# A change to a kernel

A Trainium2 kernel in raw Bass. Each change is traced through the code before it is run; then its result is given, and at the end why.

## The inputs

From the reference program:

~~~python
D_MODEL = 2048
BATCH = 1
SEQ = 256
DEPTH = 2
N_MIXERS = 2
N_HEADS = 16
HEAD_DIM = D_MODEL // N_HEADS
ATTN_WIDTH = N_HEADS * HEAD_DIM
MOBA_BLOCK = 256
MOBA_TOPK = 3
Q_CHUNK = 8
ROPE_THETA = 10000.0
CONV_WIDTH = D_MODEL
CONV_K = 31
RMS_EPS = 1e-6
LN_EPS = 1e-5
NEG = -1e30
N_ATTN_LAYERS = (DEPTH + 1) // 2
N_CONV_LAYERS = DEPTH // 2
kernel_name = "hybrid_moba_conformer_sandwich"
_drawn_inputs = setup_inputs
def setup_inputs(seed: int = 0) -> dict:
    key = jax.random.key(seed)
    ks = jax.random.split(key, 16)
    f32 = jnp.float32
    nrm = lambda k, shape, scale: jax.random.normal(k, shape, f32) * scale
    return {
        "x": nrm(ks[0], (BATCH, SEQ, D_MODEL), 1.0),
        "pre_norm_g": 1.0 + nrm(ks[1], (DEPTH, D_MODEL), 0.05),
        "post_norm_g": 1.0 + nrm(ks[2], (DEPTH, D_MODEL), 0.05),
        "attn_w_in": nrm(ks[3], (N_ATTN_LAYERS, D_MODEL, 4 * ATTN_WIDTH), D_MODEL ** -0.5),
        "attn_w_out": nrm(ks[4], (N_ATTN_LAYERS, ATTN_WIDTH, D_MODEL), ATTN_WIDTH ** -0.5),
        "conv_w_in": nrm(ks[5], (N_CONV_LAYERS, D_MODEL, 3 * CONV_WIDTH), D_MODEL ** -0.5),
        "conv_b_in": nrm(ks[6], (N_CONV_LAYERS, 2 * CONV_WIDTH), 0.02),
        "conv_w_dw": nrm(ks[7], (N_CONV_LAYERS, CONV_K, CONV_WIDTH), CONV_K ** -0.5),
        "conv_b_dw": nrm(ks[8], (N_CONV_LAYERS, CONV_WIDTH), 0.02),
        "conv_ln_g": 1.0 + nrm(ks[9], (N_CONV_LAYERS, CONV_WIDTH), 0.05),
        "conv_ln_b": nrm(ks[10], (N_CONV_LAYERS, CONV_WIDTH), 0.02),
        "conv_w_out": nrm(ks[11], (N_CONV_LAYERS, CONV_WIDTH, D_MODEL), CONV_WIDTH ** -0.5),
        "conv_b_out": nrm(ks[12], (N_CONV_LAYERS, D_MODEL), 0.02),
    }
def setup_inputs(seed=0):
    import zlib
    import numpy as np
    out = dict(_drawn_inputs(seed))
    spreads = {}
    factors = {'conv_b_in': 4.332, 'conv_ln_b': 4.847}
    for name, (base, spread) in spreads.items():
        noise = np.random.default_rng([zlib.crc32(name.encode()), seed]).standard_normal(out[name].shape)
        drawn = base * np.exp(spread * noise) if base else spread * noise
        out[name] = __import__('jax').numpy.asarray(drawn.astype(out[name].dtype))
    for name, factor in factors.items():
        out[name] = (out[name] * factor).astype(out[name].dtype)
    return out
~~~

## The kernel

This version passes the check below. Parts that the changes do not touch are left out, as marked.

~~~python
import numpy as np
from contextlib import ExitStack
import concourse.bass as bass
from concourse import mybir
P = 128
SEQ = 256
D = 2048
MT = SEQ // P
KT = D // P
NCOL = 512
SL_K = 2
SLICES = KT // SL_K
RING = 4
LOADS = 4
G = 4
NG = D // NCOL
HALF = 64
TAPS = 31
PAD = TAPS - 1
UW = PAD + SEQ
SCALE = float(P) ** -0.5
RMS_EPS = 1e-6
LN_EPS = 1e-5
S_QKVZ = 0
S_OUT0 = S_QKVZ + 4 * NG * SLICES
S_AG = S_OUT0 + NG * SLICES
S_Z = S_AG + 2 * NG * SLICES
S_OUT1 = S_Z + NG * SLICES
V_PRE0, V_PRE1, V_BA, V_BG, V_BDW, V_LNG, V_LNB = range(0, 7 * KT, KT)
NPRE = 2 * KT
NVEC = 5 * KT
ROOT_AT = 27
FINAL_AT = (28, 30)
ROWS_AT = (7, 9, 11, 23)
LEAD = 2
SPLIT_AFTER = ((0,), (1,), (2,), (3,), (4, 5), (6,), (7, 8), (9,))
SQUARES_AFTER = (1, 2, 3, 5)
STAGED = 4
OUT_PARTS = ([slice(c, c + NCOL) for c in range(0, D, NCOL)],
             [slice(0, 768), slice(768, 1408), slice(1408, 1792), slice(1792, D)])
DW_ROWS = TAPS * KT // 4
def build(nc, x, pre_g, post_g, w_in0, w_out0, w_in1, b_in, w_dw, b_dw, ln_g, ln_b, w_out1, b_out,
          rope_cos, rope_sin, identity, causal, out):
    f32, f32r = mybir.dt.float32, mybir.dt.float32r
    ALU, ACT, AX = mybir.AluOpType, mybir.ActivationFunctionType, mybir.AxisListType
    ctx = ExitStack()
    with ctx:
        def sem(name):
            return ctx.enter_context(nc.semaphore(name))
        arena = ctx.enter_context(nc.sbuf_tensor("arena", [P, 207 * 256], f32))
        KB = 1024
        base = nc.sbuf_base - 207 * KB
        def at(name, offset, shape, dt=f32):
            size = 4
            for n in shape[1:]:
                size *= n
            if dt == mybir.dt.bfloat16:
                size //= 2
            assert offset + size <= 207 * KB, name
            return nc.alloc_sbuf_tensor_at(name, shape, dt, offset=base + offset)
        raw = at("raw", 0, [P, LOADS, 4, NCOL])
        w_hi = at("w_hi", 32 * KB, [P, RING, SL_K, NCOL], f32r)
        w_lo = at("w_lo", 48 * KB, [P, RING, SL_K, NCOL], f32r)
        xrow = at("xrow", 64 * KB, [P, MT, D])
        A = 80 * KB
        xT_hi = at("xT_hi", A, [P, KT, SEQ], f32r)
        xT_lo = at("xT_lo", A + 16 * KB, [P, KT, SEQ], f32r)
        gpost0 = at("gpost0", A, [P, D])
        B = 112 * KB
# ... lines 70 to 92 left out
        C = 176 * KB
# ... lines 94 to 103 left out
        vec = at("vec", C + 20 * KB, [P, NPRE + NVEC])
# ... lines 105 to 107 left out
        ident = at("ident", C + 24 * KB + 512, [P, P])
# ... lines 109 to 127 left out
        acc = ctx.enter_context(nc.psum_tensor("acc", [P, 2, MT, NCOL], f32))
        X = [ctx.enter_context(nc.psum_tensor(f"X{i}", [P, NCOL], f32)) for i in range(4)]
        raw_ready = [sem(f"raw_ready{i}") for i in range(LOADS)]
        hi_ready = [sem(f"hi_ready{i}") for i in range(RING)]
        lo_ready = [sem(f"lo_ready{i}") for i in range(RING)]
        w_used = [sem(f"w_used{i}") for i in range(RING)]
        first_hi = [sem(f"first_hi{i}") for i in range(RING)]
        first_lo = [sem(f"first_lo{i}") for i in range(RING)]
        first_used = [sem(f"first_used{i}") for i in range(RING)]
        rows_out = sem("rows_out")
        acc_read = sem("acc_read")
        half_in = [sem("half_in0"), sem("half_in1")]
        x0_in = sem("x0_in")
        x_in = [sem(f"x_in{i}") for i in range(NG)]
        ident_in = sem("ident_in")
        pre_in = sem("pre_in")
        vec_in = sem("vec_in")
        dw_in = sem("dw_in")
        rope_in = sem("rope_in")
        gpost0_in = sem("gpost0_in")
        bcast1_in = sem("bcast1_in")
        vec_T = sem("vec_T")
        vec_ready = sem("vec_ready")
        const_set = sem("const_set")
        xT_done = sem("xT_done")
        xhi_ready = sem("xhi_ready")
        xlo_ready = sem("xlo_ready")
# ... lines 155 to 199 left out
        def cols(w):
            return w.rearrange("(t p) n -> p t n", p=P)
        def rounds(first, it, per, s):
            in_loop = first == S_AG and not isinstance(it, int)
            shift = RING if in_loop or first + s >= S_AG + RING else 0
            return it * (per // RING) + (first + s - shift) // RING + 1
        def apart(first, it, s):
            return first == S_AG and isinstance(it, int) and it == 0 and s < RING
        def hi_of(first, it, s):
            return w_first[s][0][:] if apart(first, it, s) else w_hi[:, s % RING]
        def lo_of(first, it, s):
            return w_first[s][1][:] if apart(first, it, s) else w_lo[:, s % RING]
        def units(h, m):
            return SLICES + (RING * m + h + 1 if h < RING else RING + h + 1)
        def loaded(first, it, per, s):
            n = it * (per // 2 // LOADS) + (first + s) // 2 // LOADS + 1
            if first == S_AG:
                return 16 * n + 16 * (n - S_AG // 2 // LOADS)
            return 16 * n + (16 * ((S_Z - S_AG) // 2 // LOADS) if first > S_AG else 0)
        @block.sync
        def _(sp):
            def load(first, it, per, j, w, col):
                u = first // 2 + j
                slot = u % LOADS
                if first or not isinstance(it, int) or it or j >= LOADS:
                    for i in (0, 1):
                        sp.wait_ge(lo_ready[(2 * u + i) % RING],
                                   rounds(first - 2 * LOADS, it, per, 2 * j + i))
                kg = j % 4
                sp.dma_start(raw[:, slot], cols(w)[:, 4 * kg:4 * kg + 4, bass.ds(col, NCOL)]
                             ).then_inc(raw_ready[slot], 16)
            xv = x.rearrange("b (m p) n -> p (b m) n", p=P)
            c = slice(0, SEQ)
            sp.dma_start(xrow[:, :, c], xv[:, :, c]).then_inc(x0_in, 16)
            sp.dma_start(ident[:], identity).then_inc(ident_in, 16)
            wv = cols(w_in0[0])
            def half_load(n, half, done):
                k = 2 * SL_K * n + SL_K * half
                sp.dma_start(raw[:, n, half * SL_K:(half + 1) * SL_K], wv[:, k:k + SL_K, 0:NCOL]).then_inc(done, 16)
            half_load(0, 0, half_in[0])
            c = slice(SEQ, NCOL)
            sp.dma_start(xrow[:, :, c], xv[:, :, c]).then_inc(x_in[0], 16)
            half_load(0, 1, raw_ready[0])
            for n in range(1, NG):
                c = slice(n * NCOL, (n + 1) * NCOL)
                sp.dma_start(xrow[:, :, c], xv[:, :, c]).then_inc(x_in[n], 16)
                if n == 1:
                    half_load(1, 0, half_in[1])
                    half_load(1, 1, raw_ready[1])
                else:
                    load(S_QKVZ, 0, 32, n, w_in0[0], 0)
            for v, rows, src in ((V_BA, 2 * KT, b_in), (V_BDW, KT, b_dw), (V_LNG, KT, ln_g), (V_LNB, KT, ln_b)):
                sp.dma_start(vec_rows[v - NPRE:v - NPRE + rows, :], src.rearrange("l (t c) -> (l t) c", c=P)
                             ).then_inc(vec_in, 16)
            sp.dma_start(cos_t[:], rope_cos).then_inc(rope_in, 16)
            sp.dma_start(sin_t[:], rope_sin).then_inc(rope_in, 16)
            sp.dma_start(mask[:], causal).then_inc(rope_in, 16)
            sp.dma_start(dw_rows[:], w_dw[0].rearrange("k (t c) -> (k t) c", c=P)
                         .rearrange("(q r) c -> r q c", r=DW_ROWS)).then_inc(dw_in, 16)
            for j in range(4, 16):
                load(S_QKVZ, 0, 32, j, w_in0[0], (j // 4) * D)
            with sp.Fori(1, NG) as g:
                for j in range(16):
                    load(S_QKVZ, g, 32, j, w_in0[0], g * NCOL + (j // 4) * D)
            for j in range(16):
                load(S_OUT0, 0, 32, j, w_out0[0], (j // 4) * NCOL)
                if j == 3:
                    sp.wait_ge(w_used[RING - 1], rounds(S_OUT0, 0, 0, -1))
                    sp.dma_start(gpost0[:], post_g[0:1].to_broadcast([P, D])).then_inc(gpost0_in, 16)
            def pair_load(i, j):
                    u = S_AG // 2 + j
                    for r in (0, 1):
                        old = 2 * j + r - 2 * LOADS
                        if not isinstance(i, int):
                            sp.wait_ge(lo_ready[old % RING], rounds(S_AG, i, 16, old))
                        elif 0 <= old < RING:
                            sp.wait_ge(first_lo[old], 1)
                        else:
                            sp.wait_ge(lo_ready[old % RING], rounds(S_AG - 2 * LOADS, 0, 16, 2 * j + r))
                    kg = j % 4
                    for e in (0, 1):
                        sp.dma_start(raw[:, u % LOADS, :, e * SEQ:(e + 1) * SEQ],
                                     cols(w_in1[0])[:, 4 * kg:4 * kg + 4,
                                                    bass.ds(i * NCOL + (j // 4) * SEQ + e * D, SEQ)]
                                     ).then_inc(raw_ready[u % LOADS], 16)
            for j in range(8):
                pair_load(0, j)
# ... lines 287 to 292 left out
            for j in range(16):
                load(S_OUT1, 0, 32, j, w_out1[0], (j // 4) * NCOL)
                if j == 5:
                    sp.wait_ge(fT_done, NG)
                    sp.dma_start(gpost1[:], post_g[1:2].to_broadcast([P, D])).then_inc(bcast1_in, 16)
                    sp.dma_start(bout[:], b_out[0:1].to_broadcast([P, D])).then_inc(bcast1_in, 16)
            ov = out.rearrange("b (m p) n -> p (b m) n", p=P)
            n = 0
            for m in range(MT):
                for c in OUT_PARTS[m]:
                    n += 1
                    sp.wait_ge(o_ready, n)
                    sp.dma_start(ov[:, m, c], xrow[:, m, c]).then_inc(stored, 16)
            sp.wait_ge(stored, 16 * n)
        @block.tensor
        def _(pe):
            def row_products(first, s, m, hi, lo):
                par = ((first + s) // SLICES) % 2
                a, rows = acc[:, par, m], slice(m * P, (m + 1) * P)
                wh, wl = hi_of(first, 0, s), lo_of(first, 0, s)
                for i in range(SL_K):
                    k = SL_K * (s % SLICES) + i
                    nc.tensor.matmul(a, hi[:, k, rows], wh[:, i], start=(k == 0), stop=False)
                    nc.tensor.matmul(a, hi[:, k, rows], wl[:, i], start=False, stop=False)
                    last = nc.tensor.matmul(a, lo[:, k, rows], wh[:, i], start=False, stop=(k == KT - 1))
                return last
            def slice_products(first, it, per, s, hi, lo):
                slot = s % RING
                par = ((first + s) // SLICES) % 2
                pe.wait_ge(lo_ready[slot], rounds(first, it, per, s))
                order = [(i, m) for i in range(SL_K) for m in range(MT)]
                for n, (i, m) in enumerate(order):
# ... lines 325 to 329 left out
                    last = nc.tensor.matmul(a, lo[:, k, rows], w_hi[:, slot, i], start=False,
                                            stop=(k == KT - 1))
                last.then_inc(w_used[slot], 1)
            def pair_T(rows, bank, tile):
                for i in range(2):
                    for m in range(MT):
                        last = nc.tensor.transpose(bank[:, i * SEQ + m * P:i * SEQ + (m + 1) * P],
                                                   rows[:, m, (tile + i) * P:(tile + i + 1) * P], ident[:])
                return last
            def row_T(h, m):
                pe.wait_ge(x1_ready[m], h + 1)
                for i in range(2):
                    last = nc.tensor.transpose(X[h % 4][:, i * SEQ + m * P:i * SEQ + (m + 1) * P],
                                               xrow[:, m, (2 * h + i) * P:(2 * h + i + 1) * P], ident[:])
                last.then_inc(xT_done, 1)
            def acc_free(b):
                o = b - 2
                if 0 <= o < 32:
                    pe.wait_ge(rows_out, o + 1)
                if 16 <= o < 20:
                    pe.wait_ge(acc_read, o - 15)
                if o >= 32:
                    pe.wait_ge(y_ready, MT * (o - 31))
            def input_T(layer, h):
                if layer == 0:
                    if h == 0:
                        pe.wait_ge(x0_in, 16)
                    elif h == 1 or h % 2 == 0:
                        pe.wait_ge(x_in[h // 2], 16)
                    if h == 3:
                        pe.wait_ge(vec_ready, 1)
                    if h >= 4:
                        pe.wait_ge(xlo_ready, h - 3)
                else:
                    for m in range(MT):
                        pe.wait_ge(x1_ready[m], h + 1)
                    pe.wait_ge(xlo_ready, units(h - 4, 1))
                pair_T(xrow, X[h % 4], 2 * h).then_inc(xT_done, 1)
            def staged_products(h):
                slot = h % RING
                n = h + 1
                passes = [(xT_hi, w_hi, ((xhi_ready, n), (hi_ready[slot], rounds(S_QKVZ, 0, 0, h)))),
                          (xT_lo, w_hi, ((xlo_ready, n),)),
                          (xT_hi, w_lo, ((lo_ready[slot], rounds(S_QKVZ, 0, 0, h)),))]
                for p, (xs, ws, needs) in enumerate(passes):
                    for which, count in needs:
                        pe.wait_ge(which, count)
                    for i in range(SL_K):
                        k = SL_K * h + i
                        for m in range(MT):
                            last = nc.tensor.matmul(acc[:, 0, m], xs[:, k, m * P:(m + 1) * P],
                                                    ws[:, slot, i], start=(k == 0 and p == 0), stop=False)
                last.then_inc(w_used[slot], 1)
            def first_block():
                for h in range(SLICES):
                    if h < STAGED:
                        staged_products(h)
                    else:
                        pe.wait_ge(xlo_ready, h + 1)
                        slice_products(S_QKVZ, 0, 32, h, xT_hi, xT_lo)
                    if h + 2 < SLICES:
                        input_T(0, h + 2)
            def keep_clock(n):
                for _ in range(n):
                    nc.tensor.matmul(acc[:, 0, 0], idle[:, 0:P], idle[:], start=True, stop=True)
            pe.wait_ge(const_set, 2)
            keep_clock(6)
            pe.wait_ge(ident_in, 16)
            input_T(0, 0)
            pe.wait_ge(pre_in, 16)
            nc.tensor.transpose(X[3][:, 0:NPRE], pre_rows[:], ident[0:NPRE, 0:NPRE]).then_inc(vec_T, 1)
            keep_clock(5)
            input_T(0, 1)
            first_block()
            def scores(g, h):
                s = X[h]
                nc.tensor.matmul(s[:, P:2 * P], qT[:, h, P:SEQ], kT[:, h, 0:P], start=True, stop=True)
                nc.tensor.matmul(s[:, 0:P], qT[:, h, 0:P], kT[:, h, 0:P], start=True, stop=True)
                nc.tensor.matmul(s[:, 2 * P:3 * P], qT[:, h, P:SEQ], kT[:, h, P:SEQ], start=True, stop=True
                                 ).then_inc(s_done, 1)
            def probs_T(g, h):
                pe.wait_ge(p_ready, G * g + h + 1)
                for i in range(3):
                    last = nc.tensor.transpose(X[h][:, i * P:(i + 1) * P], probs[:, h, i * P:(i + 1) * P], ident[:])
                last.then_inc(pT_done, 1)
            def values(g):
                pe.wait_ge(pT_ready, G * (g + 1))
                pe.wait_ge(rows_out, 4 * g + 3)
                for h in range(G):
                    c = slice(h * P, (h + 1) * P)
                    nc.tensor.matmul(X[0][:, c], pT[:, h, 0:P], v_row[:, 0, c], start=True, stop=True)
                    nc.tensor.matmul(X[1][:, c], pT[:, h, P:2 * P], v_row[:, 0, c], start=True, stop=False)
                    last = nc.tensor.matmul(X[1][:, c], pT[:, h, 2 * P:3 * P], v_row[:, 1, c],
                                            start=False, stop=True)
                last.then_inc(pv_done, 1)
            def gated_T(g):
                pe.wait_ge(u_ready, g + 1)
                pair_T(u_row, X[2], 0)
                pair_T(u_row, X[3], 2).then_inc(uT_done, 1)
            def group(g, first):
                for s in range(SLICES if first else 0, 4 * SLICES):
# ... lines 431 to 443 left out
                    if s == 14:
# ... lines 445 to 449 left out
                        pair_T(q_row, X[0], 0)
                        pair_T(q_row, X[1], 2).then_inc(qT_done, 1)
                    if s == 20:
                        pe.wait_ge(rope_step, 6 * g + 6)
                        if not first:
                            pe.wait_ge(ulo_ready, g)
                        pair_T(k_row, X[2], 0)
                        pair_T(k_row, X[3], 2).then_inc(kT_done, 1)
                    if s == 22:
                        pe.wait_ge(qT_ready, g + 1)
# ... lines 460 to 491 left out
            def first_rows(h, m):
                pe.wait_ge(first_lo[h], 1)
                pe.wait_ge(xlo_ready, units(h, m))
                last = row_products(S_AG, h, m, xT_hi, xT_lo)
                if m:
                    last.then_inc(first_used[h], 1)
# ... lines 498 to 518 left out
            def conv_input_pair(h, buf, first):
                pe.wait_ge(rows_out, 20 + h + 1)
                if not first:
                    pe.wait_ge(sig_ready, h)
                pair_T(ag_row[:, buf], X[0], 0)
                pair_T(ag_row[:, buf], X[1], 2).then_inc(agT_done, 1)
            def two_blocks(i, first):
                for s in range(SLICES if first else 0, 2 * SLICES):
                    if s % SLICES == 0:
                        if first:
                            acc_free(20 + s // SLICES)
                        else:
                            pe.wait_ge(rows_out, 20 + 2 * i + s // SLICES - 1)
                    slice_products(S_AG, i, 16, s, xT_hi, xT_lo)
                    if s == 1 and not first:
                        conv_input_pair(2 * i - 1, 1, False)
                    if s == 9:
                        conv_input_pair(2 * i, 0, first)
# ... lines 537 to 539 left out
            def conv_rows(j):
                pe.wait_ge(conv_done, G * (j + 1))
                if j:
                    pe.wait_ge(c_ready, MT * j)
                else:
                    pe.wait_ge(sig_ready, 2 * NG)
                for m in range(MT):
                    for c in range(G):
                        last = nc.tensor.transpose(X[3 - 3 * m][:, c * P:(c + 1) * P],
                                                   cT[:, G * j + c, m * P:(m + 1) * P], ident[:])
                    last.then_inc(cR_done, 1)
            def final_T(n):
                pe.wait_ge(norm_ready, n + 1)
                pe.wait_ge(rows_out, 28 + n + 1)
                if n:
                    pe.wait_ge(silu_ready, n)
                    pe.wait_ge(t_ready, n)
                for b in range(2):
                    pair_T(c_row, X[b], 4 * n + 2 * b)
                    last = pair_T(z_row1, X[2 + b], 4 * n + 2 * b)
                last.then_inc(fT_done, 1)
# ... lines 561 to 579 left out
            def last_products(m):
                for s in range(4 * SLICES - RING, 4 * SLICES):
                    slot = s % RING
                    pe.wait_ge(lo_ready[slot], rounds(S_OUT1, 0, 0, s))
                    for i in range(SL_K):
                        k = SL_K * (s % SLICES) + i
# ... lines 586 to 590 left out
                                                stop=(k == KT - 1))
                return last
            last_products(0).then_inc(row0_done, 1)
            last_products(1).then_inc(row1_done, 1)
        @block.scalar
        def _(act):
            def high(first, it, per, s):
                u = first // 2 + s // 2
                slot = s % RING
                if isinstance(it, int) and first + it == 0 and s in (0, 2):
                    act.wait_ge(half_in[s // 2], 16)
                else:
                    act.wait_ge(raw_ready[u % LOADS], loaded(first, it, per, s))
                half = s % 2
                if apart(first, it, s):
                    nc.scalar.activation(w_first[s][0][:], raw[:, u % LOADS, 2 * half:2 * half + 2], ACT.Copy
                                         ).then_inc(first_hi[s], 1)
                    return
                if first or not isinstance(it, int) or it or s >= RING:
                    act.wait_ge(w_used[slot], rounds(first, it, per, s) - 1)
                nc.scalar.activation(w_hi[:, slot], raw[:, u % LOADS, 2 * half:2 * half + 2], ACT.Copy
                                     ).then_inc(hi_ready[slot], 1)
            def block_rows(first, it, per, s, dst, scale, func=ACT.Copy):
                act.wait_ge(w_used[RING - 1], rounds(first, it, per, s))
                par = ((first + s) // SLICES) % 2
                for m in range(MT):
                    last = nc.scalar.activation(dst[:, m], acc[:, par, m], func, scale=scale[:, m:m + 1])
                last.then_inc(rows_out, 1)
            def row_high(h, m):
                act.wait_ge(xT_done, units(h, m))
                if h == RING - 1:
                    act.wait_ge(acc_read, NG)
                for c in range(2):
                    t = 2 * h + c
                    last = nc.scalar.activation(
                        xT_hi[:, t, m * P:(m + 1) * P], X[h % 4][:, c * SEQ + m * P:c * SEQ + (m + 1) * P], ACT.Copy,
                        scale=vec[:, V_PRE1 + t:V_PRE1 + t + 1])
                last.then_inc(xhi_ready, 1)
            def input_high(layer, n, vcol):
                act.wait_ge(xT_done, units(n, 1) if layer else n + 1)
                for c in range(2):
                    t = 2 * n + c
                    last = nc.scalar.activation(
                        xT_hi[:, t], X[n % 4][:, c * SEQ:(c + 1) * SEQ], ACT.Copy,
                        scale=vec[:, vcol + t:vcol + t + 1])
                last.then_inc(xhi_ready, 1)
            def squares(junk, row, m, n, before):
                if before:
                    act.wait_ge(ssq_ready, before)
                nc.scalar.activation(junk, row, ACT.Square, accum_out=ssq[:, m, n:n + 1]).then_inc(ssq_ready, 1)
            act.dma_start(pre_rows[:], pre_g.rearrange("l (t c) -> (l t) c", c=P)).then_inc(pre_in, 16)
            act.wait_ge(vec_T, 1)
            nc.scalar.activation(vec[:, 0:NPRE], X[3][:, 0:NPRE], ACT.Copy).then_inc(vec_ready, 1)
            act.wait_ge(vec_ready, 1)
            def input_squares(junk, n, m, before):
                squares(junk, xrow[:, m, n * NCOL:(n + 1) * NCOL], m, n, before)
            act.wait_ge(x0_in, 16)
            for h in range(SLICES):
                input_high(0, h, V_PRE0)
                for s in SPLIT_AFTER[h]:
                    high(S_QKVZ, 0, 32, s)
                if h in SQUARES_AFTER:
                    n = SQUARES_AFTER.index(h)
                    act.wait_ge(x_in[n // 2], 16)
                    input_squares(junk0[:], n // 2, n % 2, n)
            for n in range(len(SQUARES_AFTER), SLICES):
                act.wait_ge(x_in[n // 2], 16)
                input_squares(junk0[:], n // 2, n % 2, n)
            def heads_high(g):
                act.wait_ge(uT_done, g + 1)
                for b in range(2):
                    last = nc.scalar.activation(uT_hi[:, bass.ds(g * 4 + 2 * b, 2)], X[2 + b][:], ACT.Copy)
                last.then_inc(uhi_ready, 1)
            def group_end(s, g):
                if s == 3:
                    if not (isinstance(g, int) and g == 0):
                        act.wait_ge(u_ready, g)
                    block_rows(S_QKVZ, g, 32, 31, z_row, rms[0], ACT.Silu)
                if s == 7:
                    heads_high(g)
            def exponentials(g, h, first):
                if h == 0 and not first:
                    act.wait_ge(pT_done, G * g)
                act.wait_ge(negmax_ready, G * g + h + 1)
                for m in range(MT):
                    c = slice(0, P) if m == 0 else slice(P, 3 * P)
                    last = nc.scalar.activation(probs[:, h, c], X[h][:, c], ACT.Exp, bias=neg_max[:, h, m:m + 1],
                                                scale=SCALE, accum_out=row_sum[:, h, m:m + 1])
                last.then_inc(p_ready, 1)
            def group(g, first):
                for s in range(SLICES + LEAD if first else 0, 4 * SLICES):
# ... lines 682 to 684 left out
                    if s == 12 and first:
                        act.wait_ge(vec_T, 2)
                        nc.scalar.activation(vec[:, NPRE:NPRE + NVEC], X[1][:, 0:NVEC], ACT.Copy)
                        nc.scalar.activation(taps[:], X[0][:, 0:TAPS * KT], ACT.Copy).then_inc(vec_ready, 1)
                    if s == 11:
                        if first:
# ... lines 691 to 713 left out
            def out0_squares(n):
                for m in range(MT):
                    if n == NG - 1 and m == 0:
                        act.wait_ge(row0_done, 1)
                    else:
                        act.wait_ge(w_used[RING - 1], rounds(S_OUT0, 0, 0, 8 * n + 7))
                    squares(junk1[:], acc[:, n % 2, m], m, n, 8 + MT * n + m)
                    if n == NG - 1 and m == 0:
                        row_high(0, 0)
                        row_high(1, 0)
                act.wait_ge(ssq_ready, 8 + MT * (n + 1))
                act.sem_inc(rows_out, 1)
# ... lines 726 to 734 left out
            def row_squares(n, m):
                act.wait_ge(x1_ready[m], 2 * n + 2)
                input_squares(junk2[:], n, m, 16 + NG * m + n)
# ... lines 738 to 761 left out
            def conv_input_parts(h, buf, first):
                act.wait_ge(agT_done, h + 1)
                if not first:
                    act.wait_ge(gated, h - 1)
                for c in range(2):
                    last = nc.scalar.activation(u_pad[:, bass.ds(h * 2 + c, 1), PAD:UW],
                                                X[0][:, c * SEQ:(c + 1) * SEQ], ACT.Identity,
                                                bias=vec[:, bass.ds(h * 2 + V_BA + c, 1)])
                for c in range(2):
                    last = nc.scalar.activation(sig[:, buf, c], X[1][:, c * SEQ:(c + 1) * SEQ], ACT.Sigmoid,
                                                bias=vec[:, bass.ds(h * 2 + V_BG + c, 1)])
                last.then_inc(sig_ready, 1)
# ... lines 774 to 806 left out
            def affine_silu(n):
                act.wait_ge(fT_done, n + 1)
                if n:
                    act.wait_ge(vlo_ready, n)
                for c in range(4):
                    t = 4 * n + c
                    last = nc.scalar.activation(t_buf[:, c], X[c // 2][:, (c % 2) * SEQ:(c % 2 + 1) * SEQ], ACT.Silu,
                                                scale=vec[:, V_LNG + t:V_LNG + t + 1],
                                                bias=vec[:, V_LNB + t:V_LNB + t + 1])
                last.then_inc(silu_ready, 1)
            def final_high(n):
                act.wait_ge(t_ready, n + 1)
                nc.scalar.activation(vT_hi[:, 4 * n:4 * n + 4], t_buf[:], ACT.Copy).then_inc(vhi_ready, 1)
            def out1_squares(n):
                for m in range(MT):
                    act.wait_ge(y_ready, MT * n + m + 1)
                    squares(junk1[:], y1[:, m, n * NCOL:(n + 1) * NCOL], m, n, 24 + MT * n + m)
# ... lines 824 to 835 left out
        def _(dve):
            def low(first, it, per, s):
                u = first // 2 + s // 2
                slot = s % RING
                half = s % 2
                if apart(first, it, s):
                    dve.wait_ge(first_hi[s], 1)
                else:
                    dve.wait_ge(hi_ready[slot], rounds(first, it, per, s))
                nc.vector.tensor_tensor(lo_of(first, it, s), raw[:, u % LOADS, 2 * half:2 * half + 2],
                                        hi_of(first, it, s).bitcast(f32), ALU.subtract
                                        ).then_inc(first_lo[s] if apart(first, it, s) else lo_ready[slot], 1)
            def row_low(h, m):
                dve.wait_ge(xhi_ready, units(h, m))
                for c in range(2):
                    t, rows = 2 * h + c, slice(m * P, (m + 1) * P)
                    last = nc.vector.scalar_tensor_tensor(
                        out=xT_lo[:, t, rows], in0=X[h % 4][:, c * SEQ + m * P:c * SEQ + (m + 1) * P],
                        scalar=vec[:, V_PRE1 + t:V_PRE1 + t + 1], in1=xT_hi[:, t, rows].bitcast(f32),
                        op0=ALU.mult, op1=ALU.subtract)
                last.then_inc(xlo_ready, 1)
            def input_low(layer, n, vcol):
                dve.wait_ge(xhi_ready, units(n, 1) if layer else n + 1)
                for c in range(2):
                    t = 2 * n + c
                    last = nc.vector.scalar_tensor_tensor(
                        out=xT_lo[:, t], in0=X[n % 4][:, c * SEQ:(c + 1) * SEQ],
                        scalar=vec[:, vcol + t:vcol + t + 1], in1=xT_hi[:, t].bitcast(f32),
                        op0=ALU.mult, op1=ALU.subtract)
                last.then_inc(xlo_ready, 1)
            def mean_square(first):
                nc.vector.tensor_scalar(mean_sq, first, 1.0 / D, RMS_EPS, ALU.mult, ALU.add).then_inc(ms_ready, 1)
            def mean_of_parts(ready, count):
                dve.wait_ge(ssq_ready, ready)
                nc.vector.reduce_sum(mean_sum, ssq, AX.X).then_inc(sum_ready, 1)
                dve.wait_ge(sum_ready, count)
                mean_square(mean_sum)
            for h in range(SLICES):
                input_low(0, h, V_PRE0)
                for s in SPLIT_AFTER[h]:
                    low(S_QKVZ, 0, 32, s)
            dve.wait_ge(rope_in, 48)
            mean_of_parts(8, 1)
            def gate_outputs(g):
                dve.wait_ge(pv_done, g + 1)
                dve.wait_ge(rows_out, 4 * (g + 1))
                dve.wait_ge(inv_ready, g + 1)
                for m in range(MT):
                    for h in range(G):
                        c = slice(h * P, (h + 1) * P)
                        last = nc.vector.scalar_tensor_tensor(
                            out=u_row[:, m, c], in0=X[m][:, c], scalar=inv_sum[:, h, m:m + 1], in1=z_row[:, m, c],
                            op0=ALU.mult, op1=ALU.mult)
                last.then_inc(u_ready, 1)
            def heads_low(g):
                dve.wait_ge(uhi_ready, g + 1)
                for b in range(2):
                    t = bass.ds(g * 4 + 2 * b, 2)
                    last = nc.vector.tensor_tensor(uT_lo[:, t], X[2 + b][:].rearrange("p (t r) -> p t r", t=2),
                                                   uT_hi[:, t].bitcast(f32), ALU.subtract)
                last.then_inc(ulo_ready, 1)
            def group_end(s, g):
                if s == 4:
                    gate_outputs(g)
                if s == 7:
                    heads_low(g)
            def maxima(g, h):
                dve.wait_ge(s_done, G * g + h + 1)
                diagonal = X[h][:].rearrange("p (i t k) -> p i t k", i=2, t=2)[:, :, 0]
                nc.vector.tensor_tensor(diagonal, diagonal, mask[:].rearrange("p (i k) -> p i k", i=1)
                                        .to_broadcast([P, 2, P]), ALU.add).then_inc(masked, 1)
                dve.wait_ge(masked, G * g + h + 1)
                nc.vector.reduce_max(row_max[:, h, 0:1], X[h][:, 0:P], AX.X)
                nc.vector.reduce_max(row_max[:, h, 1:2], X[h][:, P:3 * P], AX.X).then_inc(max_ready, 1)
                dve.wait_ge(max_ready, G * g + h + 1)
                nc.vector.tensor_scalar(neg_max[:, h], row_max[:, h], -SCALE, None, ALU.mult
                                        ).then_inc(negmax_ready, 1)
# ... lines 913 to 930 left out
            def out0_rows(n, ms=(0, 1)):
                if n == 0:
                    dve.wait_ge(gpost0_in, 16)
                for m in ms:
                    dve.wait_ge(ssq_ready, 8 + MT * n + m + 1)
                    c = slice(n * NCOL, (n + 1) * NCOL)
                    last = nc.vector.tensor_tensor(y0[:, m, c], acc[:, n % 2, m], gpost0[:, c], ALU.mult)
                    if m == 1:
                        last.then_inc(acc_read, 1)
# ... lines 940 to 946 left out
            low(S_AG, 0, 16, RING - 1)
            def mean_but_last(ready, count):
                dve.wait_ge(ssq_ready, ready)
                nc.vector.reduce_sum(mean_sum, ssq[:, :, 0:NG - 1], AX.X).then_inc(sum_ready, 1)
                dve.wait_ge(sum_ready, count)
                nc.vector.tensor_scalar(mean_part, mean_sum, 1.0 / D, RMS_EPS, ALU.mult, ALU.add
                                        ).then_inc(part_ready, 1)
            def mean_with_last(ready, part):
                dve.wait_ge(ssq_ready, ready)
                dve.wait_ge(part_ready, part)
                nc.vector.scalar_tensor_tensor(out=mean_sq, in0=ssq[:, :, NG - 1], scalar=1.0 / D, in1=mean_part,
                                               op0=ALU.mult, op1=ALU.add).then_inc(ms_ready, 1)
            mean_but_last(14, 2)
            def residual(c, r, y, done):
                for m in range(MT):
                    last = nc.vector.scalar_tensor_tensor(
                        out=xrow[:, m, c], in0=y[:, m, c], scalar=rms[r][:, m:m + 1], in1=xrow[:, m, c],
                        op0=ALU.mult, op1=ALU.add)
                last.then_inc(done, 1)
            def row_mean(m):
                dve.wait_ge(ssq_ready, 15 + m)
                dve.wait_ge(part_ready, 1)
                nc.vector.scalar_tensor_tensor(out=mean_sq[:, m:m + 1], in0=ssq[:, m, NG - 1:NG], scalar=1.0 / D,
                                               in1=mean_part[:, m:m + 1], op0=ALU.mult, op1=ALU.add
                                               ).then_inc(ms_ready, 1)
            def row_residual(m, hs):
                for h in hs:
                    c = slice(h * SEQ, (h + 1) * SEQ)
                    nc.vector.scalar_tensor_tensor(
                        out=xrow[:, m, c], in0=y0[:, m, c], scalar=rms[1][:, m:m + 1], in1=xrow[:, m, c],
                        op0=ALU.mult, op1=ALU.add).then_inc(x1_ready[m], 1)
# ... lines 978 to 1054 left out
            def out1_biased(n, m):
                if n == NG - 1:
                    if m == 0:
                        dve.wait_ge(row0_done, 2)
                    else:
                        dve.wait_ge(row1_done, 1)
                else:
                    dve.wait_ge(w_used[RING - 1], rounds(S_OUT1, 0, 0, 8 * n + 7))
                if n == 0:
                    dve.wait_ge(bcast1_in, 32)
                c = slice(n * NCOL, (n + 1) * NCOL)
                nc.vector.tensor_tensor(y1[:, m, c], acc[:, n % 2, m], bout[:, c], ALU.add).then_inc(y_ready, 1)
            def out1_gained(n, m):
                dve.wait_ge(y_ready, MT * n + m + 1)
                c = slice(n * NCOL, (n + 1) * NCOL)
                nc.vector.tensor_tensor(yg1[:, m, c], y1[:, m, c], gpost1[:, c], ALU.mult).then_inc(yg_ready, 1)
# ... lines 1071 to 1080 left out
            def last_residual(m, c):
                nc.vector.scalar_tensor_tensor(
                    out=xrow[:, m, c], in0=yg1[:, m, c], scalar=rms[3][:, m:m + 1], in1=xrow[:, m, c],
                    op0=ALU.mult, op1=ALU.add).then_inc(o_ready, 1)
            def last_mean(ready, m):
                dve.wait_ge(ssq_ready, ready)
                dve.wait_ge(part_ready, 2)
                nc.vector.scalar_tensor_tensor(out=mean_sq[:, m:m + 1], in0=ssq[:, m, NG - 1:NG], scalar=1.0 / D,
                                               in1=mean_part[:, m:m + 1], op0=ALU.mult, op1=ALU.add
                                               ).then_inc(ms_ready, 1)
# ... lines 1091 to 1107 left out
            def inverse_root(out_, in_, power, ready, count, done):
                pool.wait_ge(ready, count)
                nc.gpsimd.tensor_tensor(out_, in_, power, ALU.pow).then_inc(done, 1)
# ... lines 1111 to 1134 left out
            def low(first, it, per, s):
                u = first // 2 + s // 2
                slot = s % RING
                half = s % 2
                pool.wait_ge(hi_ready[slot], rounds(first, it, per, s))
                nc.gpsimd.tensor_tensor(w_lo[:, slot], raw[:, u % LOADS, 2 * half:2 * half + 2],
                                        w_hi[:, slot].bitcast(f32), ALU.subtract).then_inc(lo_ready[slot], 1)
# ... lines 1142 to 1159 left out
_ROPE_THETA = 10000.0
def kernel(x, pre_norm_g, post_norm_g, attn_w_in, attn_w_out, conv_w_in, conv_b_in, conv_w_dw, conv_b_dw,
# ... lines 1162 to 1173 left out
        identity=np.eye(P, dtype=np.float32), causal=np.triu(np.full((P, P), -1e30, np.float32), 1))
    nc = bacc.Bacc("TRN2", target_bir_lowering=False, num_devices=1)
    arrays, args = {}, {}
    for name, value in ins.items():
        a = np.ascontiguousarray(value)
        arrays[f"in_{name}"] = a
        args[name] = nc.dram_tensor(f"in_{name}", a.shape, mybir.dt.from_np(a.dtype), kind="ExternalInput").ap()
    args["out"] = nc.dram_tensor("out", (1, SEQ, D), mybir.dt.float32, kind="ExternalOutput").ap()
# ... lines 1182 to 1185 left out
~~~

## The check

Each version is built for the chip and then run in the instruction-level simulator with its race detector on. The run must end, and the outputs must be finite and agree with the reference within bounds. A version can fail by a data race, a semaphore race, a deadlock, NaN or inf, wrong values, a read of memory that it has not written, or a refusal by the build. The simulator fills memory that was never written with NaN and refuses most reads of bytes that still belong to an earlier tile. The race detector takes semaphore waits and drains, with what follows from them, as order. Queue order serves between TensorE's matmuls and transposes, except in the row-tile case below; on another engine it does not order a compute instruction's write after an earlier compute instruction's read, whatever the distance. It also counts as data races, when nothing orders them, two engines on one PSUM bank and 32-partition quadrant, reads included; two matmuls from different row tiles of one tiling mode into one bank and quadrant; and two Pool instructions in which different Q7 cores both read or both write the same 16 partitions, the cores being counted from each operand's start partition. A wait on an engine's compute instruction covers its earlier compute instructions. Most reads of SBUF or PSUM bytes last written under another tensor's name are refused, padding included.

## Change 1, to the kernel above

~~~diff
--- before.py
+++ after.py
@@ -33,7 +33,8 @@
 FINAL_AT = (28, 30)
 ROWS_AT = (7, 9, 11, 23)
 LEAD = 2
-SPLIT_AFTER = ((0,), (1,), (2,), (3,), (4, 5), (6,), (7, 8), (9,))
+SPLIT_AFTER = ((), (), (2,), (3,), (4, 5), (6,), (7, 8), (9,))
+FINE = 2
 SQUARES_AFTER = (1, 2, 3, 5)
 STAGED = 4
 OUT_PARTS = ([slice(c, c + NCOL) for c in range(0, D, NCOL)],
@@ -136,9 +137,12 @@
         first_used = [sem(f"first_used{i}") for i in range(RING)]
         rows_out = sem("rows_out")
         acc_read = sem("acc_read")
-        half_in = [sem("half_in0"), sem("half_in1")]
-        x0_in = sem("x0_in")
-        x_in = [sem(f"x_in{i}") for i in range(NG)]
+        tile_in = [sem(f"tile_in{i}") for i in range(2 * FINE - 1)]
+        half_in = sem("half_in")
+        x_in = [sem(f"x_in{i}") for i in range(6)]
+        tile_xhi, tile_xlo = sem("tile_xhi"), sem("tile_xlo")
+        tile_whi, tile_wlo = sem("tile_whi"), sem("tile_wlo")
+        tile_T = sem("tile_T")
         ident_in = sem("ident_in")
         pre_in = sem("pre_in")
         vec_in = sem("vec_in")
@@ -211,6 +215,10 @@
             return w_first[s][1][:] if apart(first, it, s) else w_lo[:, s % RING]
         def units(h, m):
             return SLICES + (RING * m + h + 1 if h < RING else RING + h + 1)
+        def x_chunk(h):
+            return h if h < 4 else 2 + h // 2
+        def of_tile(t, even, pair, count):
+            return (even, t // 2 + 1) if t % 2 == 0 else (pair, count)
         def loaded(first, it, per, s):
             n = it * (per // 2 // LOADS) + (first + s) // 2 // LOADS + 1
             if first == S_AG:
@@ -229,25 +237,28 @@
                 sp.dma_start(raw[:, slot], cols(w)[:, 4 * kg:4 * kg + 4, bass.ds(col, NCOL)]
                              ).then_inc(raw_ready[slot], 16)
             xv = x.rearrange("b (m p) n -> p (b m) n", p=P)
-            c = slice(0, SEQ)
-            sp.dma_start(xrow[:, :, c], xv[:, :, c]).then_inc(x0_in, 16)
-            sp.dma_start(ident[:], identity).then_inc(ident_in, 16)
             wv = cols(w_in0[0])
-            def half_load(n, half, done):
-                k = 2 * SL_K * n + SL_K * half
-                sp.dma_start(raw[:, n, half * SL_K:(half + 1) * SL_K], wv[:, k:k + SL_K, 0:NCOL]).then_inc(done, 16)
-            half_load(0, 0, half_in[0])
-            c = slice(SEQ, NCOL)
-            sp.dma_start(xrow[:, :, c], xv[:, :, c]).then_inc(x_in[0], 16)
-            half_load(0, 1, raw_ready[0])
-            for n in range(1, NG):
-                c = slice(n * NCOL, (n + 1) * NCOL)
-                sp.dma_start(xrow[:, :, c], xv[:, :, c]).then_inc(x_in[n], 16)
-                if n == 1:
-                    half_load(1, 0, half_in[1])
-                    half_load(1, 1, raw_ready[1])
-                else:
-                    load(S_QKVZ, 0, 32, n, w_in0[0], 0)
+            def x_load(first, last):
+                c = slice(first * SEQ, (last + 1) * SEQ)
+                sp.dma_start(xrow[:, :, c], xv[:, :, c]).then_inc(x_in[x_chunk(first)], 16)
+            def w_load(n, first, last, done):
+                k = 2 * SL_K * n
+                sp.dma_start(raw[:, n, first:last + 1], wv[:, k + first:k + last + 1, 0:NCOL]).then_inc(done, 16)
+            x_load(0, 0)
+            w_load(0, 0, 0, tile_in[0])
+            w_load(0, 1, 1, tile_in[1])
+            x_load(1, 1)
+            w_load(0, 2, 2, tile_in[2])
+            w_load(0, 3, 3, raw_ready[0])
+            x_load(2, 2)
+            w_load(1, 0, 1, half_in)
+            x_load(3, 3)
+            w_load(1, 2, 3, raw_ready[1])
+            x_load(4, 5)
+            load(S_QKVZ, 0, 32, 2, w_in0[0], 0)
+            x_load(6, 7)
+            load(S_QKVZ, 0, 32, 3, w_in0[0], 0)
+            load(S_QKVZ, 0, 32, 4, w_in0[0], D)
             for v, rows, src in ((V_BA, 2 * KT, b_in), (V_BDW, KT, b_dw), (V_LNG, KT, ln_g), (V_LNB, KT, ln_b)):
                 sp.dma_start(vec_rows[v - NPRE:v - NPRE + rows, :], src.rearrange("l (t c) -> (l t) c", c=P)
                              ).then_inc(vec_in, 16)
@@ -256,7 +267,7 @@
             sp.dma_start(mask[:], causal).then_inc(rope_in, 16)
             sp.dma_start(dw_rows[:], w_dw[0].rearrange("k (t c) -> (k t) c", c=P)
                          .rearrange("(q r) c -> r q c", r=DW_ROWS)).then_inc(dw_in, 16)
-            for j in range(4, 16):
+            for j in range(5, 16):
                 load(S_QKVZ, 0, 32, j, w_in0[0], (j // 4) * D)
             with sp.Fori(1, NG) as g:
                 for j in range(16):
@@ -352,11 +363,8 @@
                     pe.wait_ge(y_ready, MT * (o - 31))
             def input_T(layer, h):
                 if layer == 0:
-                    if h == 0:
-                        pe.wait_ge(x0_in, 16)
-                    elif h == 1 or h % 2 == 0:
-                        pe.wait_ge(x_in[h // 2], 16)
-                    if h == 3:
+                    pe.wait_ge(x_in[x_chunk(h)], 16)
+                    if h == 1:
                         pe.wait_ge(vec_ready, 1)
                     if h >= 4:
                         pe.wait_ge(xlo_ready, h - 3)
@@ -364,7 +372,14 @@
                     for m in range(MT):
                         pe.wait_ge(x1_ready[m], h + 1)
                     pe.wait_ge(xlo_ready, units(h - 4, 1))
-                pair_T(xrow, X[h % 4], 2 * h).then_inc(xT_done, 1)
+                if layer == 0 and h < FINE:
+                    for t in (2 * h, 2 * h + 1):
+                        for m in range(MT):
+                            last = nc.tensor.transpose(X[t][:, m * P:(m + 1) * P], xrow[:, m, t * P:(t + 1) * P],
+                                                       ident[:])
+                        last.then_inc(xT_done if t % 2 else tile_T, 1)
+                else:
+                    pair_T(xrow, X[h % 4], 2 * h).then_inc(xT_done, 1)
             def staged_products(h):
                 slot = h % RING
                 n = h + 1
@@ -380,8 +395,29 @@
                             last = nc.tensor.matmul(acc[:, 0, m], xs[:, k, m * P:(m + 1) * P],
                                                     ws[:, slot, i], start=(k == 0 and p == 0), stop=False)
                 last.then_inc(w_used[slot], 1)
+            def tile_products(t):
+                slot = t // 2
+                n = t // 2 + 1
+                passes = [(xT_hi, w_hi, (of_tile(t, tile_xhi, xhi_ready, n), of_tile(t, tile_whi, hi_ready[slot], 1))),
+                          (xT_lo, w_hi, (of_tile(t, tile_xlo, xlo_ready, n),)),
+                          (xT_hi, w_lo, (of_tile(t, tile_wlo, lo_ready[slot], 1),))]
+                for p, (xs, ws, needs) in enumerate(passes):
+                    for which, count in needs:
+                        pe.wait_ge(which, count)
+                    for m in range(MT):
+                        last = nc.tensor.matmul(acc[:, 0, m], xs[:, t, m * P:(m + 1) * P], ws[:, slot, t % 2],
+                                                start=(t == 0 and p == 0), stop=False)
+                if t % 2:
+                    last.then_inc(w_used[slot], 1)
             def first_block():
-                for h in range(SLICES):
+                tile_products(0)
+                input_T(0, 1)
+                tile_products(1)
+                tile_products(2)
+                input_T(0, 2)
+                tile_products(3)
+                input_T(0, 3)
+                for h in range(FINE, SLICES):
                     if h < STAGED:
                         staged_products(h)
                     else:
@@ -395,11 +431,10 @@
             pe.wait_ge(const_set, 2)
             keep_clock(6)
             pe.wait_ge(ident_in, 16)
-            input_T(0, 0)
             pe.wait_ge(pre_in, 16)
             nc.tensor.transpose(X[3][:, 0:NPRE], pre_rows[:], ident[0:NPRE, 0:NPRE]).then_inc(vec_T, 1)
+            input_T(0, 0)
             keep_clock(5)
-            input_T(0, 1)
             first_block()
             def scores(g, h):
                 s = X[h]
@@ -597,8 +632,8 @@
             def high(first, it, per, s):
                 u = first // 2 + s // 2
                 slot = s % RING
-                if isinstance(it, int) and first + it == 0 and s in (0, 2):
-                    act.wait_ge(half_in[s // 2], 16)
+                if isinstance(it, int) and first + it == 0 and s == 2:
+                    act.wait_ge(half_in, 16)
                 else:
                     act.wait_ge(raw_ready[u % LOADS], loaded(first, it, per, s))
                 half = s % 2
@@ -638,23 +673,43 @@
                 if before:
                     act.wait_ge(ssq_ready, before)
                 nc.scalar.activation(junk, row, ACT.Square, accum_out=ssq[:, m, n:n + 1]).then_inc(ssq_ready, 1)
+            act.dma_start(ident[:], identity).then_inc(ident_in, 16)
             act.dma_start(pre_rows[:], pre_g.rearrange("l (t c) -> (l t) c", c=P)).then_inc(pre_in, 16)
             act.wait_ge(vec_T, 1)
             nc.scalar.activation(vec[:, 0:NPRE], X[3][:, 0:NPRE], ACT.Copy).then_inc(vec_ready, 1)
             act.wait_ge(vec_ready, 1)
             def input_squares(junk, n, m, before):
                 squares(junk, xrow[:, m, n * NCOL:(n + 1) * NCOL], m, n, before)
-            act.wait_ge(x0_in, 16)
+            def wait_columns(n):
+                for i in sorted({x_chunk(2 * n), x_chunk(2 * n + 1)}):
+                    act.wait_ge(x_in[i], 16)
+            def tile_high(t):
+                h, c = t // 2, t % 2
+                ready, n = of_tile(t, tile_T, xT_done, h + 1)
+                act.wait_ge(ready, n)
+                nc.scalar.activation(xT_hi[:, t], X[t][:, 0:SEQ], ACT.Copy,
+                                     scale=vec[:, V_PRE0 + t:V_PRE0 + t + 1]
+                                     ).then_inc(xhi_ready if c else tile_xhi, 1)
+                if t == 2 * FINE - 1:
+                    act.wait_ge(raw_ready[0], 16)
+                else:
+                    act.wait_ge(tile_in[t], 16)
+                nc.scalar.activation(w_hi[:, h, c], raw[:, 0, t], ACT.Copy
+                                     ).then_inc(hi_ready[h] if c else tile_whi, 1)
             for h in range(SLICES):
-                input_high(0, h, V_PRE0)
+                if h < FINE:
+                    tile_high(2 * h)
+                    tile_high(2 * h + 1)
+                else:
+                    input_high(0, h, V_PRE0)
                 for s in SPLIT_AFTER[h]:
                     high(S_QKVZ, 0, 32, s)
                 if h in SQUARES_AFTER:
                     n = SQUARES_AFTER.index(h)
-                    act.wait_ge(x_in[n // 2], 16)
+                    wait_columns(n // 2)
                     input_squares(junk0[:], n // 2, n % 2, n)
             for n in range(len(SQUARES_AFTER), SLICES):
-                act.wait_ge(x_in[n // 2], 16)
+                wait_columns(n // 2)
                 input_squares(junk0[:], n // 2, n % 2, n)
             def heads_high(g):
                 act.wait_ge(uT_done, g + 1)
@@ -870,8 +925,24 @@
                 nc.vector.reduce_sum(mean_sum, ssq, AX.X).then_inc(sum_ready, 1)
                 dve.wait_ge(sum_ready, count)
                 mean_square(mean_sum)
+            def tile_low(t):
+                h, c = t // 2, t % 2
+                ready, n = of_tile(t, tile_xhi, xhi_ready, h + 1)
+                dve.wait_ge(ready, n)
+                nc.vector.scalar_tensor_tensor(
+                    out=xT_lo[:, t], in0=X[t][:, 0:SEQ], scalar=vec[:, V_PRE0 + t:V_PRE0 + t + 1],
+                    in1=xT_hi[:, t].bitcast(f32), op0=ALU.mult, op1=ALU.subtract
+                    ).then_inc(xlo_ready if c else tile_xlo, 1)
+                ready, n = of_tile(t, tile_whi, hi_ready[h], 1)
+                dve.wait_ge(ready, n)
+                nc.vector.tensor_tensor(w_lo[:, h, c], raw[:, 0, t], w_hi[:, h, c].bitcast(f32), ALU.subtract
+                                        ).then_inc(lo_ready[h] if c else tile_wlo, 1)
             for h in range(SLICES):
-                input_low(0, h, V_PRE0)
+                if h < FINE:
+                    tile_low(2 * h)
+                    tile_low(2 * h + 1)
+                else:
+                    input_low(0, h, V_PRE0)
                 for s in SPLIT_AFTER[h]:
                     low(S_QKVZ, 0, 32, s)
             dve.wait_ge(rope_in, 48)
~~~

### Trace

1. Hunks in order.
 - Constants: `SPLIT_AFTER[0]` and `[1]` become empty, and `FINE = 2` is new.
 - Semaphores: `tile_in` (3), a single `half_in`, `x_in` (6), `tile_xhi`, `tile_xlo`, `tile_whi`, `tile_wlo`, `tile_T`. `x0_in` goes.
 - Helpers `x_chunk` and `of_tile`.
 - Sync: finer `x` and `raw` loads, load 4 moved ahead of the constants, `ident` moved away, loop from 5.
 - TensorE: `input_T` waits and per-tile transposes into X[0..3]; `tile_products`; a new start of `first_block`; prologue reordered.
 - ScalarE: `high` special case, `ident` DMA, `wait_columns`, `tile_high`.
 - VectorE: `tile_low`.

2. Are all slices still split? Slices 0 and 1 leave `SPLIT_AFTER`. `tile_high(t)` writes `w_hi[:, h, c]` from `raw[:, 0, t]`: t=0 -> slot 0 half 0, t=1 -> slot 0 half 1, t=2 -> slot 1 half 0, t=3 -> slot 1 half 1. The old `high(0)` read raw[:,0,0:2] into slot 0 and `high(1)` read raw[:,0,2:4] into slot 1. The mapping is the same. `tile_low` matches. Slices 2 to 9 remain listed.

3. Loads. `w_load(0,0,0)` to `w_load(0,3,3)` take k = 0..3 into raw[:,0,0..3], signalling tile_in[0], [1], [2] and raw_ready[0]. `w_load(1,0,1,half_in)` takes k=4..5 and `w_load(1,2,3,raw_ready[1])` takes k=6..7. `high(2)` waits `half_in` at 16 and reads raw[:,1,0:2]. `high(3)` waits raw_ready[1] at loaded(0,0,32,3) = 16·1 = 16 and reads raw[:,1,2:4]. Each read has its own full count of 16, which is what the Trainium skill's DMA page asks for; no two in-flight DMAs share a semaphore here.
 `tile_high(3)` has t == 2·FINE−1 = 3 and waits raw_ready[0] at 16, so tile_in indices stop at 2, inside the list of 3.

4. x chunks. x_chunk: 0,1,2,3 -> 0..3; 4,5 -> 4; 6,7 -> 5. The loads signal x_in[0], [1], [2], [3], [4] (columns 1024..1535) and [5] (1536..2047). `input_T(0,h)` waits its own chunk for every h. `wait_columns(n)`: n=0 -> {0,1}, n=1 -> {2,3}, n=2 -> {4}, n=3 -> {5}; these cover columns n·512 to n·512+511.

5. Load 4 early: can raw slot 0 be overwritten while read? It waits lo_ready[(8+i)%4] at rounds(−8,0,32,8+i) = i//4+1 = 1, so lo_ready[0] and lo_ready[1] at 1. lo_ready[1] comes from `tile_low(3)`, the last VectorE read of raw[:,0]; a wait on it covers tiles 0 to 2. ScalarE's reads precede it through tile_whi or hi_ready. Slot 0 is free. The second increment of raw_ready[0] also follows ScalarE's wait for 16, because that wait precedes hi_ready[1]. The column D equals (4//4)·D.

6. Does load 4's position make a cycle? SP stalls until lo_ready[1], with vec, rope, mask and dw DMAs behind it. lo_ready[1] needs x_in[0..1], tile_in, raw_ready[0], `ident_in` and `pre_in`. The last two are issued at the head of the ScalarE queue before any wait. All others precede load 4 on SP. `rope_in` is waited by VectorE only after its first loop. The lines that wait `vec_in` and `dw_in` are left out; ScalarE consumes vec_T at 2 only at s == 12 of `group`, after the first block. No cycle appears.

7. PE prologue: const_set, ident_in, pre_in, transpose of `pre_rows` into X[3] with vec_T; then `input_T(0,0)` needs x_in[0] and writes tile 0 to X[0] (tile_T=1) and tile 1 to X[1] (xT_done=1). ScalarE waits vec_T, copies X[3], signals vec_ready. `input_T(0,1)` writes X[2] (tile_T=2) and X[3] (xT_done=2). Does tile 3 overwrite X[3] while it is read? `if h == 1: pe.wait_ge(vec_ready, 1)` closes that; the old wait at h == 3 moved with the bank.

8. First-block run by hand.
 - tile_products(0): tile_xhi≥1, tile_whi≥1, tile_xlo≥1, tile_wlo≥1. ScalarE's tile_high(0) needs tile_T≥1 and tile_in[0]; VectorE follows. These are satisfied by what PE already issued and by `w_load(0,0,0)` on Sync.
 - input_T(0,1): as above.
 - tile_products(1): xhi_ready≥1, hi_ready[0]≥1, xlo_ready≥1, lo_ready[0]≥1; w_used[0]=1.
 - tile_products(2): tile_xhi≥2, tile_whi≥2, tile_xlo≥2, tile_wlo≥2. tile_high(2) needs tile_T≥2, already issued.
 - input_T(0,2) writes X[2], with xT_done=3.
 - tile_products(3): counts 2, 1, 2, 1; w_used[1]=1.
 - input_T(0,3) writes X[3], xT_done=4.
 - h=2: staged_products waits xhi_ready≥3, hi_ready[2]≥1, xlo_ready≥3, lo_ready[2]≥1; ScalarE's input_high(0,2) waits xT_done≥3. Then input_T(0,4).
 - h=5 issues input_T(0,7), h=7 ends. All eight inputs are transposed once, and xT_done reaches 8.

9. Is X[2] reused too soon, since `input_T(0,2)` has no xlo wait? Its tile-2 readers are tile_high(2) and tile_low(2). PE waited tile_xhi≥2 and tile_xlo≥2 in tile_products(2), directly before. X[3] by input_T(0,3): xhi_ready≥2 and xlo_ready≥2 were waited in tile_products(3). X[0] by input_T(0,4): xlo_ready≥1 is tile_low(1), whose engine ran tile_low(0) first, and tile_low(0) followed ScalarE's read. X[1] by input_T(0,5): xlo_ready≥2 covers tile 1. X[2] and X[3] at h=6,7 need 3 and 4, the units last there. Every reuse of a bank has both readers behind it.

10. Bank overlap between engines: tiles 0..3 lie in separate 2 KiB banks, so PE writing tile 1 does not meet ScalarE on tile 0. ScalarE and VectorE on one bank: tile_low(t) waits the increment of the very activation that read X[t]. For the pair form, the count n+1 remains right because tiles 1 and 3 supplied xhi_ready 1 and 2.

11. Accumulation. acc[:,0,m] is one bank per m. `start=(t == 0 and p == 0)` fires once per m, after keep_clock on the same queue. Later matmuls have start False, and staged ones have k≥4. The products are hi·hi, lo·hi, hi·lo for k=0..3, the same terms as before. Closing stop flags sit in `slice_products`, partly left out and untouched.

12. w slot reuse: high(4) waits w_used[0] ≥ 2−1 = 1, given by tile_products(1), which follows tile 0's products in PE order. high(5) needs w_used[1]≥1, from tile 3. Counts later are unchanged.

13. vec readers: ScalarE waits vec_ready before tile_high(0). VectorE reads vec behind tile_xhi, later on ScalarE's queue. Removing ScalarE's x0_in wait loses nothing, since tile_high reads X and wait_columns(0) guards xrow.

14. Operands: VectorE's tile_low has one PSUM input and one SBUF input; its subtract has two SBUF tensors from partition 0. Both shapes are [P,256] or [P,512], fp32 via bitcast. The `ident` DMA on the ScalarE queue is a plain copy. The net growth in semaphores is 8 (15 new, 7 gone).

15. keep_clock(5) reads `idle`, whose place is left out. During it ScalarE and VectorE may write `vec` (ScalarE's copy of X[3]), tiles 0,1 and slot 0 only, the last two the extent earlier input_high(0) and high(0) had; tile 2 needs tile_T=2, issued after it. No new overlap arises from printed lines.

16. Weighing: no fault was found. The riskiest access is input_T(0,2) writing X[2] with no wait of its own; it is closed by `(xT_lo, w_hi, (of_tile(t, tile_xlo, xlo_ready, n),))` in tile_products(2). The version is expected to pass.

Verdict before the run: it passes the check (chance of passing: 93 in 100).

### Result

The version passed the check. It also gave the right result on a Trainium2 chip.

## Why change 1 passed

A near version failed with a data race:

~~~text
PsumBankConflict: PSUM bank conflict (core 0): DVE READ(X0) and the earlier Activation READ(X0) both use PSUM bank 4, partitions 0-31, and nothing orders them: the earlier instruction is Activation instruction #6 and engine DVE is only synchronized with Activation instructions through #4.
Prior Instruction I-3690 : ACT Activation wait:S[xT_done]>=1 out=[dt.float32r@xT_hi_53_set+256:[[4096, 128], [1, 256]]] in=[dt.float32@X0_set+256:[[512, 128], [1, 256]], 0, dt.float32@vec_88_set+1:[[112, 128], [1, 1]], 0] func=ActivationFunctionType.Copy  update:S[xhi_ready]++1
[cut]
~~~

From that version to this one:

~~~diff
--- before.py
+++ after.py
@@ -143,4 +143,5 @@
         tile_xhi, tile_xlo = sem("tile_xhi"), sem("tile_xlo")
         tile_whi, tile_wlo = sem("tile_whi"), sem("tile_wlo")
+        tile_T = sem("tile_T")
         ident_in = sem("ident_in")
         pre_in = sem("pre_in")
@@ -364,5 +365,5 @@
                 if layer == 0:
                     pe.wait_ge(x_in[x_chunk(h)], 16)
-                    if h == 3:
+                    if h == 1:
                         pe.wait_ge(vec_ready, 1)
                     if h >= 4:
@@ -372,5 +373,12 @@
                         pe.wait_ge(x1_ready[m], h + 1)
                     pe.wait_ge(xlo_ready, units(h - 4, 1))
-                pair_T(xrow, X[h % 4], 2 * h).then_inc(xT_done, 1)
+                if layer == 0 and h < FINE:
+                    for t in (2 * h, 2 * h + 1):
+                        for m in range(MT):
+                            last = nc.tensor.transpose(X[t][:, m * P:(m + 1) * P], xrow[:, m, t * P:(t + 1) * P],
+                                                       ident[:])
+                        last.then_inc(xT_done if t % 2 else tile_T, 1)
+                else:
+                    pair_T(xrow, X[h % 4], 2 * h).then_inc(xT_done, 1)
             def staged_products(h):
                 slot = h % RING
@@ -678,6 +686,7 @@
             def tile_high(t):
                 h, c = t // 2, t % 2
-                act.wait_ge(xT_done, h + 1)
-                nc.scalar.activation(xT_hi[:, t], X[h][:, c * SEQ:(c + 1) * SEQ], ACT.Copy,
+                ready, n = of_tile(t, tile_T, xT_done, h + 1)
+                act.wait_ge(ready, n)
+                nc.scalar.activation(xT_hi[:, t], X[t][:, 0:SEQ], ACT.Copy,
                                      scale=vec[:, V_PRE0 + t:V_PRE0 + t + 1]
                                      ).then_inc(xhi_ready if c else tile_xhi, 1)
@@ -922,5 +931,5 @@
                 dve.wait_ge(ready, n)
                 nc.vector.scalar_tensor_tensor(
-                    out=xT_lo[:, t], in0=X[h][:, c * SEQ:(c + 1) * SEQ], scalar=vec[:, V_PRE0 + t:V_PRE0 + t + 1],
+                    out=xT_lo[:, t], in0=X[t][:, 0:SEQ], scalar=vec[:, V_PRE0 + t:V_PRE0 + t + 1],
                     in1=xT_hi[:, t].bitcast(f32), op0=ALU.mult, op1=ALU.subtract
                     ).then_inc(xlo_ready if c else tile_xlo, 1)
~~~

The easy place to break was ScalarE running ahead of VectorE. After tile 0, ScalarE goes on to tile 1 while VectorE still computes tile 0's remainder. Before its PSUM read `tile_low(0)` waits only for `tile_xhi`, which `tile_high(0)` raises, so nothing orders that read against `tile_high(1)`.

What keeps this safe is one PSUM bank per tile: `X[t][:, 0:SEQ]` in both readers, filled by `nc.tensor.transpose(X[t][:, m * P:(m + 1) * P], ...)`. With it, `tile_high(1)` reads X[1] while `tile_low(0)` reads X[0].

The near version had `X[h][:, c * SEQ:(c + 1) * SEQ]`, so tiles 0 and 1 were two halves of X0. Its message names the Activation read at `X0_set+256`, writing `xT_hi_53_set+256`, which is tile 1. The details of the DVE read of X0 are cut off, but it is `tile_low(0)`: the only other DVE reader of X0 near it, `tile_low(1)`, waits for the `xhi_ready` increment of that very Activation. The columns differ, but the message puts both in bank 4, partitions 0-31.

The deciding rule is in the message and in the Trainium skill's PSUM page: two engines on one bank and quadrant collide, reads against reads included, even at disjoint columns.

The trace in hindsight. The forecast was right. Step 10 decided it: separate banks for tiles 0..3, and each VectorE read behind the ScalarE read of that same tile. It spelled out TensorE against ScalarE, but not `tile_high(1)` beside `tile_low(0)`, the pair that failed nearby; its bank fact covers that pair. Step 9 closed the bank reuse by later transposes.

Step 16 is false in "with no wait of its own": `input_T(0,2)` waits `x_in[2]` for 16; what it lacks is a wait on X[2]'s readers, as step 9 said.

Steps 6, 11 and 15 rested partly on left-out lines: the `vec_in` and `dw_in` waits, `slice_products`, and the place of `idle`. The pass settles these doubts for the checker, and the chip run gave the right result.

To carry over. When a handoff between ScalarE and VectorE is cut into smaller pieces, check whether one engine can read the next piece while the other reads the last, and whether both pieces share a PSUM bank and quadrant; disjoint columns do not separate them.
